# A change to a kernel

A Trainium2 kernel in raw Bass. Each change is traced through the code before it is run; then its result is given, and at the end why.

## The inputs

From the reference program:

~~~python
D_MODEL = 1024
BATCH = 1
SEQ = 512
DEPTH = 2
GRID_W = 64
CTX_LEN = 256
HEAD_DIM = 64
ROPE_BASE = 10000.0
NORM_EPS = 1e-6
NEG_INF = -1e30
F32 = jnp.float32
A_HEADS = 4
A_KV_HEADS = 2
A_GROUP = A_HEADS // A_KV_HEADS
A_WINDOW = 128
A_BLOCK = 128
B_HEADS = 4
B_QK_DIM = 64
B_V_DIM = 2 * B_QK_DIM
B_BLOCK = 128
C_HEADS = 4
C_QK_DIM = 32
C_V_DIM = 2 * C_QK_DIM
C_CHUNK = 128
A_Q = A_HEADS * HEAD_DIM
A_KV = A_KV_HEADS * HEAD_DIM
B_QK = B_HEADS * 2 * B_QK_DIM
B_V = B_HEADS * B_V_DIM
C_QK = C_HEADS * C_QK_DIM
C_V = C_HEADS * C_V_DIM
SPLIT_SIZES = (A_Q, A_KV, A_KV, B_QK, B_QK, B_V, C_QK, C_QK, C_V, C_V)
IN_WIDTH = sum(SPLIT_SIZES)
SPLIT_POINTS = tuple(int(s) for s in np.cumsum(SPLIT_SIZES)[:-1])
MIX_WIDTH = A_Q + B_V + C_V
D_FF = 2816
CONV_W = 3
N_MOD = 6
kernel_name = "hybrid_parallel_groups_diffusion_trunk"
_drawn_inputs = setup_inputs
def setup_inputs(seed: int = 0) -> dict:
    key = jax.random.key(seed)
    ks = jax.random.split(key, 20)
    nrm = lambda k, shape, s: jax.random.normal(k, shape, F32) * s
    gam = 1.0 - 2.0 ** (-5.0 - np.arange(C_HEADS))
    logit0 = jnp.asarray(np.log(gam / (1.0 - gam)).astype(np.float32))
    return {
        "x": nrm(ks[0], (BATCH, SEQ, D_MODEL), 1.0),
        "c": nrm(ks[1], (BATCH, D_MODEL), 1.0),
        "ctx": nrm(ks[2], (BATCH, CTX_LEN, D_MODEL), 1.0),
        "c_ctx": nrm(ks[3], (D_MODEL,), 1.0),
        "w_mod": nrm(ks[4], (DEPTH, D_MODEL, N_MOD * D_MODEL), D_MODEL ** -0.5),
        "b_mod": nrm(ks[5], (DEPTH, N_MOD * D_MODEL), 0.01),
        "norm1_g": 1.0 + nrm(ks[6], (DEPTH, D_MODEL), 0.01),
        "norm2_g": 1.0 + nrm(ks[7], (DEPTH, D_MODEL), 0.01),
        "w_in": nrm(ks[8], (DEPTH, D_MODEL, IN_WIDTH), D_MODEL ** -0.5),
        "w_out": nrm(ks[9], (DEPTH, MIX_WIDTH, D_MODEL), MIX_WIDTH ** -0.5),
        "attn_sink": nrm(ks[10], (DEPTH, A_HEADS), 0.5),
        "diff_lambda": nrm(ks[11], (DEPTH, 4, B_QK_DIM), 0.1),
        "diff_subln_g": 1.0 + nrm(ks[12], (DEPTH, B_V_DIM), 0.01),
        "ret_decay_logit": logit0[None, None, :] + nrm(ks[13], (DEPTH, 2, C_HEADS), 0.01),
        "w_up": nrm(ks[14], (DEPTH, D_MODEL, 2 * D_FF), D_MODEL ** -0.5),
        "conv_w": nrm(ks[15], (DEPTH, CONV_W, 2 * D_FF), CONV_W ** -0.5),
        "conv_b": nrm(ks[16], (DEPTH, 2 * D_FF), 0.01),
        "w_down": nrm(ks[17], (DEPTH, D_FF, D_MODEL), D_FF ** -0.5),
        "final_g": 1.0 + nrm(ks[18], (D_MODEL,), 0.01),
    }
def setup_inputs(seed=0):
    import zlib
    import numpy as np
    out = dict(_drawn_inputs(seed))
    spreads = {}
    factors = {'norm1_g': 7.457,
     'norm2_g': 5.979,
     'attn_sink': 8.0,
     'diff_subln_g': 22.355,
     'conv_b': 6.992,
     'final_g': 31.833}
    for name, (base, spread) in spreads.items():
        noise = np.random.default_rng([zlib.crc32(name.encode()), seed]).standard_normal(out[name].shape)
        drawn = base * np.exp(spread * noise) if base else spread * noise
        out[name] = __import__('jax').numpy.asarray(drawn.astype(out[name].dtype))
    for name, factor in factors.items():
        out[name] = (out[name] * factor).astype(out[name].dtype)
    return out
~~~

## The kernel

This version passes the check below. Parts that the changes do not touch are left out, as marked.

~~~python
from contextlib import ExitStack
import math
import numpy as np
import concourse.bass as bass
from concourse import mybir
F32 = mybir.dt.float32
F32R = mybir.dt.float32r
ACT = mybir.ActivationFunctionType
ALU = mybir.AluOpType
AXX = mybir.AxisListType.X
P = 128
D, KD8, LAT, CTX, LAYERS = 1024, 8, 512, 256, 2
TOK = LAT + CTX
EPS = 1e-6
GRID_W, ROPE_BASE = 64, 10000.0
FF, KH = 2816, 11
HD = 64
SCALE = HD ** -0.5
CQ = 32
T_KA, T_KB, T_KR, T_VA, T_GR, T_QA, T_QB, T_QR, N_IN = 0, 1, 5, 6, 13, 15, 17, 21, 22
N_KV = 13
V_A, V_B, V_C, V_G, V_W = 0, 128, 640, 896, 1152
SEGS = [("in_kv", N_KV, 8), ("in_q", N_IN - N_KV, 8), ("out", 8, 8),
        ("up0", 22, 8), ("down0", 8, KH), ("up1", 22, 8), ("down1", 8, KH)]
PER_LAYER = sum(n for _, n, _ in SEGS)
MODS = 48
# ... lines 27 to 30 left out
def constants():
# ... lines 32 to 45 left out
    cols = np.tile(np.arange(GRID_W, dtype=np.float32), LAT // GRID_W)
# ... lines 47 to 83 left out
def turn_groups(steps):
    groups, ends = [], []
    for s, (kind, h, *_) in enumerate(steps):
        if kind == "B":
            groups.append((s, 0, V_B + P * h, P, 256 + P * h))
        else:
            groups += [(s, c, V_A + HD * h, HD, HD * (2 * h + c)) for c in range(2)]
        ends.append(len(groups))
    return groups, ends
def trunk(nc, xin, cin, cbin, wk8, wk11, wmod, vin, finalg, lamin, kin, rin, out):
# ... lines 94 to 103 left out
    def groups_of(l, name):
        return [(0, LAT), (LAT, TOK)] if l == 0 or name == "in_kv" else [(0, LAT)]
    def in_sbuf(l, t):
        return seg_at[l, "in_kv"][0] + t + 1
    def tiles_of(l):
        return 6 if l == 0 else 4
    stack = ExitStack()
    with stack:
        def sb(name, cols, dt=F32, rows=P):
            return stack.enter_context(nc.sbuf_tensor(name, [rows, cols], dt))
        xT = sb("xT", KD8 * TOK)[:, :].rearrange("p (k t) -> p k t", k=KD8)
        with ExitStack() as own:
            hT = own.enter_context(nc.sbuf_tensor("hT", [P, 2 * KD8 * TOK], F32R))
        with ExitStack() as own:
            vtok = own.enter_context(nc.sbuf_tensor("vtok", [P, 6 * V_W], F32))
            hm = own.enter_context(nc.sbuf_tensor("attn_scratch", [P, 2 * KD8 * TOK - 6 * V_W], F32))
        hold = sb("hT_bytes", 2 * KD8 * TOK)
        with ExitStack() as own:
            gT = own.enter_context(nc.sbuf_tensor("gT", [P, 2 * KH * TOK], F32R))
        pTt = sb("pT", N_IN * TOK)
        raw = [sb(f"raw{j}", KH * P) for j in range(2)]
        wsp = [sb(f"wsplit{j}", 2 * KH * P, F32R) for j in range(2)]
        tm = sb("tmp", 2 * TOK + 2 * D)
# ... lines 127 to 144 left out
        rsd = sb("rsd", 16)
# ... lines 146 to 150 left out
        G = [stack.enter_context(nc.psum_tensor(f"G{j}", [P, 1024], F32)) for j in range(2)]
        X0 = stack.enter_context(nc.psum_tensor("X0", [P, 1024], F32))
        X1 = stack.enter_context(nc.psum_tensor("X1", [P, 1024], F32))
        hTv = hT[:, :].rearrange("p (s k t) -> p s k t", s=2, k=KD8)
        gTv = gT[:, :].rearrange("p (s k t) -> p s k t", s=2, k=KH)
# ... lines 156 to 161 left out
        WT = [hm[:, (4 + p) * TOK:(5 + p) * TOK] for p in range(2)]
# ... lines 163 to 171 left out
        sq, sacc = tm[:, 0:TOK], tm[:, TOK:2 * TOK]
        msv = msum[:, :].rearrange("p (m c) -> p m c", c=2)
        csv = csil[:, :].rearrange("p (k c) -> p k c", k=KD8)
        mvl = [modv[:, 96 * l:96 * l + 96].rearrange("p (m c) -> p m c", c=2) for l in range(LAYERS)]
        Avl = [Amul[:, 32 * l:32 * l + 32].rearrange("p (w k c) -> p w k c", w=2, k=KD8) for l in range(LAYERS)]
        rope = tm[:, 0:R_W]
        ident, ones = kc[:, K_ID:K_ID + P], kc[:, K_ONE:K_ONE + P]
        dg = pTt[:, (N_IN - 1) * TOK:N_IN * TOK]
        NB, LS, RC, ES = (sm[:, 72 * j:72 * j + 72] for j in range(4))
        def value_bank(i):
            return G[i] if i < 2 else (X1, G[0])[i % 2]
        order = [(l, name) for l in range(LAYERS) for name, _, _ in SEGS]
        FMT = [2, 3, 4, 5, 6, 7, 0, 1]
        def vecs(l, a, w):
            return vec[:, l * VL + a:l * VL + a + w]
        def sem(name):
            return stack.enter_context(nc.semaphore(name))
# ... lines 189 to 197 left out
        m_pe, m_dv = sem("first_shift_multiplied"), sem("first_scale_multiplied")
        c_ready = sem("c_silu_ready")
        cb_ready = sem("c_silu_spread")
        cb_landed = sem("c_spread_landed")
        modok = sem("modulation_ready")
        sqd, sqa, ssd, srt, dgd, rbd = (sem(x) for x in (
            "squares_ready", "squares_added", "sums_ready", "roots_ready", "diag_ready", "rstd_spread"))
        vsd, hid, hlo = sem("scaled_ready"), sem("operand_hi"), sem("operand_lo")
        accr = sem("conv_centre_ready")
        convl = sem("conv_left_added")
        silud, prodd, ghi, glo = sem("gate_silu"), sem("gated"), sem("gated_hi"), sem("gated_lo")
        dv = sem("vector_chain")
        tabs_a = sem("table_exps")
        start_a = sem("start_act")
        start_v = sem("start_vec")
# ... lines 213 to 216 left out
        L = []
        for l in range(LAYERS):
# ... lines 219 to 233 left out
            L.append(o)
        def unit_loop(eng, l, name, body, head=0, tail=0):
            cnt = seg_at[l, name][1]
            tail += (cnt - head - tail) % 2
            for r in range(head):
                body(r, 0)
            if cnt - head - tail:
                with eng.Fori(0, (cnt - head - tail) // 2) as i:
                    body(head, i)
                    body(head + 1, i)
            for r in range(cnt - tail, cnt):
                body(r, 0)
        def flat(ap):
            return ap.rearrange("p a t -> p (a t)")
        block = stack.enter_context(nc.Block())
        @block.sync
        def _(sp):
            def weights(l, name, head=0, tail=0):
                n0, cnt, k, a0 = seg_at[l, name]
                src = wk8 if k == 8 else wk11
                def load(r, i):
                    n = n0 + r
                    if n >= 2:
                        sp.wait_ge(w_lo, 2 * i + (n - 1))
                    row = src[a0 + r] if isinstance(i, int) else flat(
                        src[bass.ds(2 * i + (a0 + r), 1)].rearrange("o p c -> p o c"))
                    sp.dma_start(raw[n % 2][:, 0:k * P], row).then_inc(w_landed[n % 2], 16)
                unit_loop(sp, l, name, load, head=2 if n0 == 0 else 0)
            def mod(m, i=0):
                if m >= 2:
                    sp.wait_ge(m_used, 2 * i + (m - 1))
                row = wmod[m + 16] if isinstance(i, int) else flat(
                    wmod[bass.ds(2 * i + (m + 16), 1)].rearrange("o p c -> p o c"))
                sp.dma_start(mraw[m % 2][:, :], row).then_inc(m_landed[m % 2], 16)
# ... lines 268 to 278 left out
            for l in range(LAYERS):
                n0, cnt, _, a0 = seg_at[l, "in_kv"]
                if l == 0:
                    for r in range(4):
# ... lines 283 to 286 left out
                        if r >= 2:
                            sp.wait_ge(w_lo, r - 1)
                        sp.dma_start(raw[r % 2][:, 0:KD8 * P], wk8[a0 + r]).then_inc(w_landed[r % 2], 16)
                    with sp.Fori(0, (cnt - 5) // 2) as i:
                        for j in range(2):
# ... lines 292 to 300 left out
                    sp.wait_ge(w_lo, cnt - 2)
                    sp.dma_start(raw[(cnt - 1) % 2][:, 0:KD8 * P], wk8[a0 + cnt - 1]).then_inc(
                        w_landed[(cnt - 1) % 2], 16)
                else:
                    weights(l, "in_kv")
                n0, cnt, _, a0 = seg_at[l, "in_q"]
                for r in range(cnt):
                    n = n0 + r
                    if r == (6 if l == 0 else 0):
                        if l == 0:
                            sp.wait_ge(m_used, 36)
                        sp.wait_ge(hlo, 16 * l + 8)
                        sp.dma_start(rope, rin).then_inc(ropeld, 16)
                    sp.wait_ge(w_lo, n - 1)
                    sp.dma_start(raw[n % 2][:, 0:KD8 * P], wk8[a0 + r]).then_inc(w_landed[n % 2], 16)
                    if l == 0 and r < 4:
                        mod(28 + 2 * r)
                        mod(29 + 2 * r)
                weights(l, "out")
                for hf in range(2):
                    if l == 0:
                        if hf == 0:
                            sp.wait_ge(L[0].ml, 8)
                            sp.dma_start(cb[:, :, :].rearrange("p c k -> p (c k)"), cbin).then_inc(cb_landed, 16)
                        n0, cnt, _, a0 = seg_at[l, f"up{hf}"]
                        def pair_loads(i):
                            for j in range(2):
                                sp.wait_ge(w_lo, 2 * i + (n0 + j - 1))
                                sp.dma_start(raw[(n0 + j) % 2][:, 0:KD8 * P], flat(
                                    wk8[bass.ds(2 * i + (a0 + j), 1)].rearrange("o p c -> p o c"))
                                ).then_inc(w_landed[(n0 + j) % 2], 16)
# ... lines 332 to 341 left out
            for k in range(KD8):
                sp.wait_ge(fin, k + 1)
                sp.dma_start(out[:, k, :], pT[:, 8 + k, 0:LAT]).then_inc(stored, 16)
            sp.wait_ge(stored, 16 * KD8)
        @block.gpsimd
        def _(pool):
            def residue(l, name, r, i):
                n0, cnt, k, _ = seg_at[l, name]
                j = (n0 + r) % 2
                pool.wait_ge(w_hi, 2 * i + (n0 + r + 1))
                nc.gpsimd.tensor_tensor(wsp[j][:, KH * P:KH * P + k * P], raw[j][:, 0:k * P],
                                        wsp[j][:, 0:k * P].bitcast(F32), ALU.subtract).then_inc(w_lo, 1)
            def residues(l, name):
                unit_loop(pool, l, name, lambda r, i: residue(l, name, r, i))
            for l in range(LAYERS):
                o = L[l]
                residues(l, "in_kv")
                def rotate(i):
                    t, w = ROPED[i]
                    pool.wait_ge(ev, in_sbuf(l, t))
                    pool.wait_ge(ropeld, 16 * (l + 1))
                    if i >= 2:
                        pool.wait_ge(o.rdone, i - 1)
                    c = R_C64 if w == HD else R_C32
                    nc.gpsimd.tensor_tensor(ropeB[i % 2], pT[:, t, 0:LAT], rope[:, c:c + LAT],
                                            ALU.mult).then_inc(o.rcos, 1)
# ... lines 368 to 373 left out
                nt = tiles_of(l)
                pool.wait_ge(o.rdone, len(ROPED))
                pool.wait_ge(o.tab, 1)
                for j in range(nt):
                    if j >= 2:
                        pool.wait_ge(o.at, j - 1)
                    qj = pT[:, T_QR, j * P:(j + 1) * P]
                    nc.gpsimd.tensor_tensor(
# ... lines 382 to 385 left out
                    if j >= 2:
                        pool.wait_ge(o.y, j - 1)
                    for d in range(2):
                        nc.gpsimd.tensor_tensor(tm[:, 512 + 256 * (j % 2) + P * d:][:, 0:P], qj,
                                                qdec[:, d * P:(d + 1) * P], ALU.mult).then_inc(o.qd, 1)
                yg = ysb[:, 0:nt]
                def spread(c0, w):
                    return cst[:, c0:c0 + 4 * nt].rearrange("p (n h) -> p n h", h=4).unsqueeze(3).to_broadcast(
                        [P, nt, 4, w])
                pool.wait_ge(o.gd, 1)
                nc.gpsimd.tensor_tensor(yg, yg, spread(48, 64), ALU.subtract).then_inc(o.gp, 1)
                pool.wait_ge(o.gp, 1)
                nc.gpsimd.tensor_tensor(ysq[:, 0:nt], yg, yg, ALU.mult).then_inc(o.gp, 1)
                pool.wait_ge(o.gd, 2)
                nc.gpsimd.tensor_tensor(cst[:, 24:24 + 4 * nt], cst[:, 72:72 + 4 * nt], half[:, 0:4 * nt],
                                        ALU.pow).then_inc(o.gp, 1)
                pool.wait_ge(o.gp, 3)
                nc.gpsimd.tensor_tensor(yg, yg, spread(24, 64), ALU.mult).then_inc(o.gp, 1)
                pool.wait_ge(o.gp, 4)
                nc.gpsimd.tensor_tensor(mix[:, 0:nt, 768:1024], mix[:, 0:nt, 768:1024], vt[:, 0:nt, V_G:V_G + 256],
                                        ALU.mult).then_inc(o.gp, 1)
                pool.wait_ge(o.gd, 3)
                nc.gpsimd.tensor_tensor(cst[:, 0:4 * nt], ssb[:, 0:4 * nt], half[:, 0:4 * nt],
                                        ALU.pow).then_inc(o.gp, 1)
                pool.wait_ge(o.gp, 6)
                mb = mix[:, 0:nt, 256:768].rearrange("p n (h e) -> p n h e", h=4)
                nc.gpsimd.tensor_tensor(mb, mb, spread(0, P), ALU.mult).then_inc(o.gp, 1)
                for name in ("out", "up0", "down0", "up1", "down1"):
                    residues(l, name)
        @block.scalar
        def _(act):
            def split_hi(l, name, r, i=0):
                n0, cnt, k, _ = seg_at[l, name]
                if isinstance(i, int) and r >= cnt:
                    nxt = order[order.index((l, name)) + 1:][:1]
                    if nxt:
                        split_hi(*nxt[0], r - cnt)
                    return
                n = n0 + r
                act.wait_ge(w_landed[n % 2], 16 * i + 16 * (n // 2 + 1))
                if n >= 2:
                    act.wait_ge(used, 2 * i + (n - 1))
                nc.scalar.activation(wsp[n % 2][:, 0:k * P], raw[n % 2][:, 0:k * P], ACT.Copy).then_inc(w_hi, 1)
            def splits_only(l, name):
                unit_loop(act, l, name, lambda r, i: split_hi(l, name, r + 2, i), tail=2)
            def square(ni, k, width, kk=None):
                if isinstance(k, int) and k == 0:
                    nc.scalar.activation(sacc[:, 0:width], xT[:, 0, 0:width], ACT.Square).then_inc(sqd, 1)
                    return
                if not (isinstance(k, int) and k == 1):
                    act.wait_ge(sqa, 7 * ni + k - 1)
                nc.scalar.activation(sq[:, 0:width], flat(xT[:, bass.ds(k, 1), 0:width]), ACT.Square).then_inc(sqd, 1)
            def squares(l, name, ni, width):
                n0 = seg_at[l, name][0]
                def body(r, i):
                    act.wait_ge(used, 2 * i + (n0 + r + 1))
                    split_hi(l, name, r + 2, i)
                    act.wait_ge(ev, 2 * i + (n0 + r + 1))
                    square(ni, r if isinstance(i, int) else 2 * i + r, width)
                unit_loop(act, l, name, body, head=2, tail=2)
            def root(ni, nt):
                nc.scalar.activation(dummy[:, ni:ni + 1], eps[:, :], ACT.Sqrt)
                act.wait_ge(ssd, ni + 1)
                nc.scalar.activation(rsd[:, 0:nt], X1[:, 0:nt], ACT.Sqrt, bias=eps[:, 0:1],
                                     scale=1.0 / D).then_inc(srt, 1)
            def operand(ni, w, gr):
                for k in range(KD8):
                    act.wait_ge(vsd, 8 * ni + k + 1)
                    for g, (a, b) in enumerate(gr):
                        ins = nc.scalar.activation(hTv[:, 0, k, a:b], tm[:, (k % 2) * TOK + a:(k % 2) * TOK + b],
                                                   ACT.Identity, bias=mvl[ni // 2][:, 24 * w + k, g:g + 1])
                    ins.then_inc(hid, 1)
            act.wait_ge(c_landed, 32)
            nc.scalar.activation(csil[:, :], cs[:, :], ACT.Silu).then_inc(c_ready, 1)
            act.wait_ge(cb_landed, 16)
            nc.scalar.activation(cb[:, :, :], cb[:, :, :], ACT.Silu).then_inc(cb_ready, 1)
            act.wait_ge(x_landed, 16)
            for k in range(KD8):
# ... lines 464 to 469 left out
            for l in range(LAYERS):
# ... lines 471 to 476 left out
                def project(name, r, i):
                    n0 = seg_at[l, name][0]
                    width = groups_of(l, name)[-1][1]
                    t0 = 0 if name == "in_kv" else N_KV
                    act.wait_ge(used, 2 * i + (n0 + r + 1))
                    nc.scalar.activation(flat(pT[:, bass.ds(2 * i + (t0 + r), 1), 0:width]),
                                         G[(n0 + r) % 2][:, 0:width], ACT.Copy,
                                         scale=kc[:, K_SC + r:K_SC + r + 1] if t0 else 1.0).then_inc(ev, 1)
                    split_hi(l, name, r + 2, i)
                unit_loop(act, l, "in_kv", lambda r, i: project("in_kv", r, i), tail=2)
# ... lines 487 to 564 left out
                for hf in range(2):
# ... lines 566 to 568 left out
                    def pair(r, i):
                        for j in range(2):
                            act.wait_ge(used, 2 * i + (n0 + r + j + 1))
                            pr = g0 + r // 2
                            if pr:
                                act.wait_ge(glo if j == 0 else prodd, i + pr)
                            cw = vecs(l, CW, 176).rearrange("p (u w) -> p u w", w=4)[
                                :, bass.ds(2 * i + (hf * 22 + r + j), 1), :].rearrange("p a w -> p (a w)")
# ... lines 577 to 579 left out
                        act.wait_ge(ev, 2 * i + (n0 + r + 2))
                        nc.scalar.activation(accs[1][:, 0:width], accs[1][:, 0:width], ACT.Silu).then_inc(silud, 1)
                        act.wait_ge(prodd, i + (g0 + r // 2 + 1))
                        nc.scalar.activation(flat(gTv[:, 0, bass.ds(i + r // 2, 1), 0:width]), accs[0][:, 0:width],
                                             ACT.Copy).then_inc(ghi, 1)
                    pair(0, 0)
                    with act.Fori(0, KH - 2) as i:
# ... lines 587 to 590 left out
                    else:
                        act.wait_ge(glo, (2 * l + 2) * KH)
                        squares(l, down, 2 * l + 2, TOK if l == 0 else LAT)
            root(4, 4)
        @block.vector
        def _(dve):
            chain = [0]
            def link(ins):
                chain[0] += 1
                ins.then_inc(dv, 1)
                dve.wait_ge(dv, chain[0])
            def add_square(ni, k, width):
                dve.wait_ge(sqd, 8 * ni + k + 1)
                if isinstance(k, int) and k > 1 or not isinstance(k, int):
                    dve.wait_ge(sqa, 7 * ni + k - 1)
                nc.vector.tensor_tensor(sacc[:, 0:width], sacc[:, 0:width], sq[:, 0:width], ALU.add).then_inc(sqa, 1)
            def norm(ni, nt):
                dve.wait_ge(srt, ni + 1)
                link(nc.vector.reciprocal(rsd[:, 8:8 + nt], rsd[:, 0:nt]))
                nc.vector.tensor_tensor(dg[:, 0:nt * P].rearrange("p (t c) -> p t c", t=nt),
                                        ident.unsqueeze(1).to_broadcast([P, nt, P]),
                                        rsd[:, 8:8 + nt].unsqueeze(2).to_broadcast([P, nt, P]),
                                        ALU.mult).then_inc(dgd, 1)
            def operand(ni, w, gr):
                Av, mv = Avl[ni // 2], mvl[ni // 2]
                def slot(k):
                    return tm[:, (k % 2) * TOK:(k % 2 + 1) * TOK]
                def scaled(k):
                    if k >= 2:
                        dve.wait_ge(hlo, 8 * ni + k - 1)
                    for g, (a, b) in enumerate(gr):
                        ins = nc.vector.scalar_tensor_tensor(slot(k)[:, a:b], xT[:, k, a:b], Av[:, w, k, g:g + 1],
                                                             X0[:, a:b], ALU.mult, ALU.mult)
                    ins.then_inc(vsd, 1)
                dve.wait_ge(rbd, ni + 1)
                scaled(0)
                scaled(1)
                for k in range(KD8):
                    dve.wait_ge(hid, 8 * ni + k + 1)
                    for g, (a, b) in enumerate(gr):
                        ins = nc.vector.scalar_tensor_tensor(hTv[:, 1, k, a:b], slot(k)[:, a:b],
                                                             mv[:, 24 * w + k, g:g + 1],
                                                             hTv[:, 0, k, a:b].bitcast(F32), ALU.add, ALU.subtract)
                    ins.then_inc(hlo, 1)
                    if k + 2 < KD8:
                        scaled(k + 2)
            def scales(l, w, n):
                gv = vecs(l, N1 if w == 0 else N2, 16).rearrange("p (k c) -> p k c", c=2)
                link(nc.vector.scalar_tensor_tensor(Avl[l][:, w, :, 0:n], mvl[l][:, 24 * w + 8:24 * w + 16, 0:n], 1.0,
                                                    gv[:, :, 0:n], ALU.add, ALU.mult))
            def modulation(l, src, a, b, n=2):
                bm = vecs(l, BM, 96).rearrange("p (m c) -> p m c", c=2)
                link(nc.vector.tensor_tensor(mvl[l][:, a:b, 0:n], src, bm[:, a:b, 0:n], ALU.add))
            def mod(row, tile, n, done, before):
                for c in range(n):
                    if before is not None and c == 0:
                        dve.wait_ge(*before)
                    ins = nc.vector.scalar_tensor_tensor(
                        (X0, X1)[c][:, :], row, 1.0, cb[:, c, :], ALU.mult, ALU.mult,
                        accum_out=msv[:, bass.ds(tile, 1), c:c + 1].rearrange("p a c -> p (a c)"))
                ins.then_inc(done, 1)
            def ring_mod(m, i, n):
                dve.wait_ge(m_landed[m % 2], 16 * i + 16 * (m // 2 + 1))
                mod(mraw[m % 2][:, :], 2 * i + (m + 16), n, m_used, (m_used, 2 * i + m) if m else (m_dv, 8))
            def residual(l, name, gate, ni=None):
                n0, cnt, _, _ = seg_at[l, name]
                width = groups_of(l, name)[-1][1]
                def add(r, i):
                    dve.wait_ge(used, 2 * i + (n0 + r + 1))
                    m = 2 * i + r
                    for g, (a, b) in enumerate(groups_of(l, name)):
                        xk = flat(xT[:, bass.ds(m, 1), a:b])
                        ga = mvl[l][:, bass.ds(m + gate * 8, 1), g:g + 1].rearrange("p a c -> p (a c)")
                        ins = nc.vector.scalar_tensor_tensor(xk, G[(n0 + r) % 2][:, a:b], ga, xk, ALU.mult, ALU.add)
                    ins.then_inc(ev, 1)
                    if ni is not None and r >= 2:
                        add_square(ni, m - 1, width)
                unit_loop(dve, l, name, add, head=2)
                if ni is not None:
                    add_square(ni, 7, width)
            nc.vector.memset(eps[:, :], EPS).then_inc(start_v, 1)
            nc.vector.memset(half[:, :], -0.5).then_inc(start_v, 1)
            dve.wait_ge(v_landed, 48)
            for l in range(LAYERS):
                link(nc.vector.tensor_scalar(nsink[:, 4 * l:4 * l + 4], vecs(l, SK, 4), -1.0, None, ALU.mult))
            lv = mraw[0][:, 0:512].rearrange("p (a b c) -> p a b c", a=4, b=2)
# ... lines 677 to 685 left out
            dve.wait_ge(cb_ready, 1)
            for j in range(8):
                dve.wait_ge(m_first[j], 16)
                mod(first_mod[:, 2 * j + 1, :], 8 + j, 2, m_dv, (m_dv, j) if j else None)
                if j == 0:
                    dve.wait_ge(start_v, 3)
                else:
                    add_square(0, j, TOK)
            dve.wait_ge(start_a, 2)
            nc.vector.tensor_scalar(cst[:, 70:90], cst[:, 20:40], 1.0, None, ALU.add).then_inc(start_v, 1)
            lam_init = [0.8 - 0.6 * math.exp(-0.3 * l) for l in range(LAYERS)]
            for l in range(LAYERS):
                link(nc.vector.tensor_tensor(nlam[:, l:l + 1], cst[:, 45 + 2 * l:46 + 2 * l],
# ... lines 699 to 702 left out
            for l in range(LAYERS):
                o = L[l]
                if l == 0:
                    dve.wait_ge(m_pe, 1)
                    modulation(0, G[0][:, 0:16].rearrange("p (m c) -> p m c", c=2), 0, 8)
                    dve.wait_ge(m_dv, 8)
                    modulation(0, msv[:, 8:16], 8, 16)
                    scales(0, 0, 2)
# ... lines 711 to 722 left out
                for r in range(N_IN - N_KV):
                    for i in ROTARY_AT[l].get(r, []):
# ... lines 725 to 729 left out
                        nc.vector.tensor_tensor(ropeA[i % 2], X0[:, 512 * (i % 2):512 * (i % 2) + LAT],
                                                rope[:, c:c + LAT], ALU.mult).then_inc(o.rsin, 1)
                        dve.wait_ge(o.rsin, i + 1)
                        dve.wait_ge(o.rcos, i + 1)
# ... lines 734 to 832 left out
                for hf in range(2):
# ... lines 834 to 837 left out
                    with dve.Fori(0, KH) as i:
# ... lines 839 to 857 left out
                        nc.vector.tensor_tensor(flat(gTv[:, 1, bass.ds(i, 1), 0:width]), accs[0][:, 0:width],
                                                flat(gTv[:, 0, bass.ds(i, 1), 0:width]).bitcast(F32),
                                                ALU.subtract).then_inc(glo, 1)
                        if l == 0:
                            ring_mod(36 + 22 * hf, i, 2 - hf)
# ... lines 863 to 865 left out
                        modulation(1, msv[:, MODS:MODS + 26], 0, 26)
                        modulation(1, msv[:, MODS + 26:2 * MODS, 0:1], 26, MODS, 1)
                        scales(1, 0, 2)
                        scales(1, 1, 1)
                    residual(l, f"down{hf}", 5, ni=2 * l + 2 if hf else None)
            norm(4, 4)
            dve.wait_ge(rbd, 5)
            for k in range(KD8):
                nc.vector.scalar_tensor_tensor(pT[:, 8 + k, 0:LAT], xT[:, k, 0:LAT], fing[:, k:k + 1], X0[:, 0:LAT],
                                               ALU.mult, ALU.mult).then_inc(fin, 1)
        @block.tensor
        def _(pe):
            def norm(ni, nt):
                pe.wait_ge(sqa, 7 * ni + 7)
                for t in range(nt):
                    ins = nc.tensor.matmul(X1[:, t:t + 1], sacc[:, t * P:(t + 1) * P], ones[:, 0:1],
                                           start=True, stop=True)
                ins.then_inc(ssd, 1)
                pe.wait_ge(dgd, ni + 1)
                for a, b in ((0, LAT), (LAT, TOK))[:1 if nt == 4 else 2]:
                    ins = nc.tensor.matmul(X0[:, a:b], ones, dg[:, a:b], start=True, stop=True)
                ins.then_inc(rbd, 1)
            def multiply(l, name, r, i, rhs, gate=None, ks=None):
                n0, cnt, k, _ = seg_at[l, name]
                n = n0 + r
                pe.wait_ge(w_lo, 2 * i + (n + 1))
                if n >= 2:
                    pe.wait_ge(ev, 2 * i + (n - 1))
                gr = groups_of(l, name)
                ks = ks or list(range(k))
                for kn, kk in enumerate(ks):
                    if gate:
                        pe.wait_ge(gate[0], gate[1] + kn + 1)
                    for pi, (ws, xs) in enumerate(((0, 0), (0, 1), (1, 0))):
                        for a, b in gr:
                            ins = nc.tensor.matmul(G[n % 2][:, a:b], Wv[n % 2][ws][:, kk, :], rhs[:, xs, kk, a:b],
                                                   start=(kn == 0 and pi == 0), stop=(kn == k - 1 and pi == 2))
                ins.then_inc(used, 1)
            def segment(l, name, rhs, gate=None, ks=None):
                unit_loop(pe, l, name, lambda r, i: multiply(
                    l, name, r, i, rhs, gate if r == 0 and isinstance(i, int) else None, ks),
                    head=2 if gate else 0)
            pe.wait_ge(c_ready, 1)
            for j in range(8):
                pe.wait_ge(m_first[j], 16)
                wj = first_mod[:, 2 * j, :].rearrange("p (k m) -> p k m", k=KD8)
                for k in range(KD8):
                    ins = nc.tensor.matmul(G[0][:, 2 * j:2 * j + 2], wj[:, k, :], csv[:, k, :],
                                           start=(k == 0), stop=(k == KD8 - 1))
            ins.then_inc(m_pe, 1)
            for l in range(LAYERS):
                o = L[l]
                nt = tiles_of(l)
                norm(2 * l, 6)
                segment(l, "in_kv", hTv, (hlo, 16 * l))
                for r in range(N_IN - N_KV):
                    multiply(l, "in_q", r, 0, hTv)
                    for i in ROTARY_AT[l].get(r, []):
                        t, w = ROPED[i]
                        pe.wait_ge(ev, in_sbuf(l, t))
                        if i >= 2:
# ... lines 927 to 930 left out
                        nc.tensor.matmul(X0[:, 512 * (i % 2):512 * (i % 2) + LAT], kc[:, sw:sw + P], pT[:, t, 0:LAT],
                                         start=True, stop=True).then_inc(o.rot, 1)
                def turn_values(i):
                    v = VALUE_ORDER[i]
                    if i == 2:
                        pe.wait_ge(o.kd, 2)
                    if i >= 3:
                        pe.wait_ge(o.vc, i - 1 if i > 3 else 1)
                    for t in range(6 if v < 7 else nt):
                        ins = nc.tensor.transpose(value_bank(i)[:, t * P:(t + 1) * P],
                                                  pT[:, T_VA + v, t * P:(t + 1) * P], ident)
                    ins.then_inc(o.vt, 1)
# ... lines 943 to 950 left out
                pe.wait_ge(o.vc, 2)
                pe.wait_ge(o.rsin, len(ROPED))
                for i, (d, n, to, prev) in enumerate(STATE_CHAIN):
                    if i >= 4:
                        pe.wait_ge(o.st, i - 3)
                    nc.tensor.matmul((G[1] if i % 4 < 2 else X0)[:, 512 * (i % 2):512 * (i % 2) + 256],
                                     kdk[:, d, n, :], vt[:, n, V_C:V_C + 256], start=True, stop=True).then_inc(o.kv, 1)
                    if i + 2 < len(VALUE_ORDER):
                        turn_values(i + 2)
                pe.wait_ge(o.st, len(STATE_CHAIN))
                pe.wait_ge(o.rdone, len(ROPED))
                def ret_scores(j):
                    if j >= 2:
                        pe.wait_ge(o.ad, j - 1)
                    pe.wait_ge(o.qd, 3 * j + 1)
                    nc.tensor.matmul(X0[:, 512 * (j % 2):512 * (j % 2) + 512], pT[:, T_KR, j * P:(j + 1) * P],
                                     tm[:, 2048 + 512 * (j % 2):2560 + 512 * (j % 2)],
                                     start=True, stop=True).then_inc(o.at, 1)
# ... lines 969 to 987 left out
                def mix_values(t):
                    s, c, vcol, w, _ = groups[t]
                    keys = steps[s][4]
                    pe.wait_ge(o.te, t + 1)
                    if t >= 1:
                        pe.wait_ge(o.oe, t)
                    for i, kt in enumerate(keys):
                        ins = nc.tensor.matmul(X1[:, 0:w], WT[t % 2][:, i * P:(i + 1) * P], vt[:, kt, vcol:vcol + w],
                                               start=(i == 0), stop=(i == len(keys) - 1))
                    ins.then_inc(o.pv, 1)
# ... lines 998 to 1031 left out
                for i, f in enumerate(FMT):
                    if i >= 2:
                        pe.wait_ge(o.ml, i - 1)
                    if i == 1:
                        pe.wait_ge(o.oe, len(groups))
                    for t in range(nt):
                        ins = nc.tensor.transpose((X0, X1)[i % 2][:, t * P:(t + 1) * P], mix[:, t, f * P:(f + 1) * P], ident)
                    ins.then_inc(o.mt, 1)
                segment(l, "out", hTv, (o.ml, 0), FMT)
                norm(2 * l + 1, nt)
                for hf in range(2):
                    segment(l, f"up{hf}", hTv, (hlo, 16 * l + 8) if hf == 0 else None)
                    segment(l, f"down{hf}", gTv, (glo, (2 * l + hf) * KH))
            norm(4, 4)
ROPED = ([(T_KA, HD)] + [(T_KB + h, HD) for h in range(4)] + [(T_KR, CQ)]
         + [(T_QA, HD), (T_QA + 1, HD)] + [(T_QB + h, HD) for h in range(4)] + [(T_QR, CQ)])
ROTARY_AT = [{4: [0, 1, 2], 5: [3, 4, 5], 6: [6, 7], 7: [8, 9], 8: [10, 11, 12]},
             {1: [0, 1], 2: [2, 3], 3: [4, 5], 4: [6], 5: [7], 6: [8], 7: [9], 8: [10, 11, 12]}]
VALUE_ORDER = [5, 6, 0, 1, 2, 3, 4, 7, 8]
ATTN_SCALED = (T_QA, T_QA + 1, T_QB, T_QB + 1, T_QB + 2, T_QB + 3)
_F, _B = [4, 5, 0, 1, 2, 3], [5, 4, 3, 2, 1, 0]
STATE_CHAIN = []
for _i in range(5):
    STATE_CHAIN.append((0, _F[_i], _F[_i + 1], _F[_i] if _i else None))
    STATE_CHAIN.append((1, _B[_i], _B[_i + 1], _B[_i] if _i else None))
def kernel(**inputs):
# ... lines 1058 to 1066 left out
    def unit(w, rows, cols):
        return w[rows][:, cols].reshape(-1, 128, 128).transpose(1, 0, 2).reshape(128, -1)
# ... lines 1069 to 1073 left out
    def row_unit(m):
        return a["w_mod"][m // MODS][:, 128 * (m % MODS):128 * (m % MODS) + 128].T
# ... lines 1076 to 1079 left out
        full = slice(None)
# ... lines 1081 to 1084 left out
        for hf in range(2):
            rows = slice(KH * 128 * hf, KH * 128 * (hf + 1))
            k11 += [unit(a["w_down"][l], rows, slice(128 * m, 128 * m + 128)) for m in range(8)]
        def fm(v):
            return v.reshape(-1, 128).T
# ... lines 1090 to 1105 left out
    args = [nc.dram_tensor(f"in_{k}", v.shape, _mybir.dt.from_np(v.dtype), kind="ExternalInput").ap()
            for k, v in arrays.items()]
    args.append(nc.dram_tensor("out", (128, 8, 512), _mybir.dt.float32, kind="ExternalOutput").ap())
# ... lines 1109 to 1112 left out
~~~

## The check

Each version is built for the chip and then run in the instruction-level simulator with its race detector on. The run must end, and the outputs must be finite and agree with the reference within bounds. A version can fail by a data race, a semaphore race, a deadlock, NaN or inf, wrong values, a read of memory that it has not written, or a refusal by the build. The simulator fills memory that was never written with NaN and refuses most reads of bytes that still belong to an earlier tile.

## Change 1, to the kernel above

~~~diff
--- before.py
+++ after.py
@@ -177,7 +177,16 @@
         rope = tm[:, 0:R_W]
         ident, ones = kc[:, K_ID:K_ID + P], kc[:, K_ONE:K_ONE + P]
         dg = pTt[:, (N_IN - 1) * TOK:N_IN * TOK]
+        dg3 = pTt[:, (N_IN - 2) * TOK:(N_IN - 1) * TOK]
         NB, LS, RC, ES = (sm[:, 72 * j:72 * j + 72] for j in range(4))
+        def slot(k):
+            return (tm[:, 0:TOK], tm[:, TOK:2 * TOK], dg3)[k % 3]
+        def lo_done(ni, k):
+            if k in POOL_LO:
+                return plo, len(POOL_LO) * ni + POOL_LO.index(k) + 1
+            mine = [j for j in range(KD8) if j not in POOL_LO]
+            return hlo, len(mine) * ni + mine.index(k) + 1
+        diags = [0, 2, 4, 6, 7]
         def value_bank(i):
             return G[i] if i < 2 else (X1, G[0])[i % 2]
         order = [(l, name) for l in range(LAYERS) for name, _, _ in SEGS]
@@ -203,6 +212,7 @@
         sqd, sqa, ssd, srt, dgd, rbd = (sem(x) for x in (
             "squares_ready", "squares_added", "sums_ready", "roots_ready", "diag_ready", "rstd_spread"))
         vsd, hid, hlo = sem("scaled_ready"), sem("operand_hi"), sem("operand_lo")
+        plo, full = sem("operand_lo_pool"), sem("operand_full")
         accr = sem("conv_centre_ready")
         convl = sem("conv_left_added")
         silud, prodd, ghi, glo = sem("gate_silu"), sem("gated"), sem("gated_hi"), sem("gated_lo")
@@ -309,7 +319,8 @@
                     if r == (6 if l == 0 else 0):
                         if l == 0:
                             sp.wait_ge(m_used, 36)
-                        sp.wait_ge(hlo, 16 * l + 8)
+                        for k in (POOL_LO[-1], KD8 - 1):
+                            sp.wait_ge(*lo_done(2 * l, k))
                         sp.dma_start(rope, rin).then_inc(ropeld, 16)
                     sp.wait_ge(w_lo, n - 1)
                     sp.dma_start(raw[n % 2][:, 0:KD8 * P], wk8[a0 + r]).then_inc(w_landed[n % 2], 16)
@@ -351,11 +362,19 @@
                 pool.wait_ge(w_hi, 2 * i + (n0 + r + 1))
                 nc.gpsimd.tensor_tensor(wsp[j][:, KH * P:KH * P + k * P], raw[j][:, 0:k * P],
                                         wsp[j][:, 0:k * P].bitcast(F32), ALU.subtract).then_inc(w_lo, 1)
-            def residues(l, name):
-                unit_loop(pool, l, name, lambda r, i: residue(l, name, r, i))
+            def residues(l, name, ni=None):
+                def body(r, i):
+                    residue(l, name, r, i)
+                    if ni is not None and r == 1 and isinstance(i, int):
+                        width = groups_of(l, name)[-1][1]
+                        for k in POOL_LO:
+                            pool.wait_ge(hid, 8 * ni + k + 1)
+                            nc.gpsimd.tensor_tensor(hTv[:, 1, k, 0:width], slot(k)[:, 0:width],
+                                                    hTv[:, 0, k, 0:width].bitcast(F32), ALU.subtract).then_inc(plo, 1)
+                unit_loop(pool, l, name, body, head=2 if ni is not None else 0)
             for l in range(LAYERS):
                 o = L[l]
-                residues(l, "in_kv")
+                residues(l, "in_kv", 2 * l)
                 def rotate(i):
                     t, w = ROPED[i]
                     pool.wait_ge(ev, in_sbuf(l, t))
@@ -411,7 +430,7 @@
                 mb = mix[:, 0:nt, 256:768].rearrange("p n (h e) -> p n h e", h=4)
                 nc.gpsimd.tensor_tensor(mb, mb, spread(0, P), ALU.mult).then_inc(o.gp, 1)
                 for name in ("out", "up0", "down0", "up1", "down1"):
-                    residues(l, name)
+                    residues(l, name, 2 * l + 1 if name == "up0" else None)
         @block.scalar
         def _(act):
             def split_hi(l, name, r, i=0):
@@ -433,7 +452,7 @@
                     nc.scalar.activation(sacc[:, 0:width], xT[:, 0, 0:width], ACT.Square).then_inc(sqd, 1)
                     return
                 if not (isinstance(k, int) and k == 1):
-                    act.wait_ge(sqa, 7 * ni + k - 1)
+                    act.wait_ge(sqa, 6 * ni + k - 1)
                 nc.scalar.activation(sq[:, 0:width], flat(xT[:, bass.ds(k, 1), 0:width]), ACT.Square).then_inc(sqd, 1)
             def squares(l, name, ni, width):
                 n0 = seg_at[l, name][0]
@@ -449,11 +468,17 @@
                 nc.scalar.activation(rsd[:, 0:nt], X1[:, 0:nt], ACT.Sqrt, bias=eps[:, 0:1],
                                      scale=1.0 / D).then_inc(srt, 1)
             def operand(ni, w, gr):
+                width = gr[-1][1]
                 for k in range(KD8):
                     act.wait_ge(vsd, 8 * ni + k + 1)
+                    mine = k in POOL_LO
                     for g, (a, b) in enumerate(gr):
-                        ins = nc.scalar.activation(hTv[:, 0, k, a:b], tm[:, (k % 2) * TOK + a:(k % 2) * TOK + b],
+                        ins = nc.scalar.activation(slot(k)[:, a:b] if mine else hTv[:, 0, k, a:b], slot(k)[:, a:b],
                                                    ACT.Identity, bias=mvl[ni // 2][:, 24 * w + k, g:g + 1])
+                    if mine:
+                        ins.then_inc(full, 1)
+                        act.wait_ge(full, len(POOL_LO) * ni + POOL_LO.index(k) + 1)
+                        ins = nc.scalar.activation(hTv[:, 0, k, 0:width], slot(k)[:, 0:width], ACT.Copy)
                     ins.then_inc(hid, 1)
             act.wait_ge(c_landed, 32)
             nc.scalar.activation(csil[:, :], cs[:, :], ACT.Silu).then_inc(c_ready, 1)
@@ -602,36 +627,37 @@
             def add_square(ni, k, width):
                 dve.wait_ge(sqd, 8 * ni + k + 1)
                 if isinstance(k, int) and k > 1 or not isinstance(k, int):
-                    dve.wait_ge(sqa, 7 * ni + k - 1)
+                    dve.wait_ge(sqa, 6 * ni + k - 1)
                 nc.vector.tensor_tensor(sacc[:, 0:width], sacc[:, 0:width], sq[:, 0:width], ALU.add).then_inc(sqa, 1)
             def norm(ni, nt):
                 dve.wait_ge(srt, ni + 1)
                 link(nc.vector.reciprocal(rsd[:, 8:8 + nt], rsd[:, 0:nt]))
-                nc.vector.tensor_tensor(dg[:, 0:nt * P].rearrange("p (t c) -> p t c", t=nt),
-                                        ident.unsqueeze(1).to_broadcast([P, nt, P]),
-                                        rsd[:, 8:8 + nt].unsqueeze(2).to_broadcast([P, nt, P]),
-                                        ALU.mult).then_inc(dgd, 1)
+                for t0, t1 in ((0, 4), (4, 6))[:1 if nt == 4 else 2]:
+                    nc.vector.tensor_tensor(dg[:, t0 * P:t1 * P].rearrange("p (t c) -> p t c", t=t1 - t0),
+                                            ident.unsqueeze(1).to_broadcast([P, t1 - t0, P]),
+                                            rsd[:, 8 + t0:8 + t1].unsqueeze(2).to_broadcast([P, t1 - t0, P]),
+                                            ALU.mult).then_inc(dgd, 1)
             def operand(ni, w, gr):
                 Av, mv = Avl[ni // 2], mvl[ni // 2]
-                def slot(k):
-                    return tm[:, (k % 2) * TOK:(k % 2 + 1) * TOK]
                 def scaled(k):
-                    if k >= 2:
-                        dve.wait_ge(hlo, 8 * ni + k - 1)
+                    if k >= 3:
+                        dve.wait_ge(*lo_done(ni, k - 3))
                     for g, (a, b) in enumerate(gr):
+                        if k == 0:
+                            dve.wait_ge(rbd, diags[ni] + g + 1)
                         ins = nc.vector.scalar_tensor_tensor(slot(k)[:, a:b], xT[:, k, a:b], Av[:, w, k, g:g + 1],
                                                              X0[:, a:b], ALU.mult, ALU.mult)
                     ins.then_inc(vsd, 1)
-                dve.wait_ge(rbd, ni + 1)
                 scaled(0)
                 scaled(1)
                 for k in range(KD8):
-                    dve.wait_ge(hid, 8 * ni + k + 1)
-                    for g, (a, b) in enumerate(gr):
-                        ins = nc.vector.scalar_tensor_tensor(hTv[:, 1, k, a:b], slot(k)[:, a:b],
-                                                             mv[:, 24 * w + k, g:g + 1],
-                                                             hTv[:, 0, k, a:b].bitcast(F32), ALU.add, ALU.subtract)
-                    ins.then_inc(hlo, 1)
+                    if k not in POOL_LO:
+                        dve.wait_ge(hid, 8 * ni + k + 1)
+                        for g, (a, b) in enumerate(gr):
+                            ins = nc.vector.scalar_tensor_tensor(hTv[:, 1, k, a:b], slot(k)[:, a:b],
+                                                                 mv[:, 24 * w + k, g:g + 1],
+                                                                 hTv[:, 0, k, a:b].bitcast(F32), ALU.add, ALU.subtract)
+                        ins.then_inc(hlo, 1)
                     if k + 2 < KD8:
                         scaled(k + 2)
             def scales(l, w, n):
@@ -656,18 +682,16 @@
                 n0, cnt, _, _ = seg_at[l, name]
                 width = groups_of(l, name)[-1][1]
                 def add(r, i):
+                    m = 2 * i + r
+                    if ni is not None and r >= 2:
+                        add_square(ni, m - 1, width)
                     dve.wait_ge(used, 2 * i + (n0 + r + 1))
-                    m = 2 * i + r
                     for g, (a, b) in enumerate(groups_of(l, name)):
                         xk = flat(xT[:, bass.ds(m, 1), a:b])
                         ga = mvl[l][:, bass.ds(m + gate * 8, 1), g:g + 1].rearrange("p a c -> p (a c)")
                         ins = nc.vector.scalar_tensor_tensor(xk, G[(n0 + r) % 2][:, a:b], ga, xk, ALU.mult, ALU.add)
                     ins.then_inc(ev, 1)
-                    if ni is not None and r >= 2:
-                        add_square(ni, m - 1, width)
                 unit_loop(dve, l, name, add, head=2)
-                if ni is not None:
-                    add_square(ni, 7, width)
             nc.vector.memset(eps[:, :], EPS).then_inc(start_v, 1)
             nc.vector.memset(half[:, :], -0.5).then_inc(start_v, 1)
             dve.wait_ge(v_landed, 48)
@@ -689,7 +713,7 @@
                 mod(first_mod[:, 2 * j + 1, :], 8 + j, 2, m_dv, (m_dv, j) if j else None)
                 if j == 0:
                     dve.wait_ge(start_v, 3)
-                else:
+                elif j < 7:
                     add_square(0, j, TOK)
             dve.wait_ge(start_a, 2)
             nc.vector.tensor_scalar(cst[:, 70:90], cst[:, 20:40], 1.0, None, ALU.add).then_inc(start_v, 1)
@@ -869,22 +893,24 @@
                         scales(1, 1, 1)
                     residual(l, f"down{hf}", 5, ni=2 * l + 2 if hf else None)
             norm(4, 4)
-            dve.wait_ge(rbd, 5)
+            dve.wait_ge(rbd, diags[4] + 1)
             for k in range(KD8):
                 nc.vector.scalar_tensor_tensor(pT[:, 8 + k, 0:LAT], xT[:, k, 0:LAT], fing[:, k:k + 1], X0[:, 0:LAT],
                                                ALU.mult, ALU.mult).then_inc(fin, 1)
         @block.tensor
         def _(pe):
             def norm(ni, nt):
-                pe.wait_ge(sqa, 7 * ni + 7)
-                for t in range(nt):
-                    ins = nc.tensor.matmul(X1[:, t:t + 1], sacc[:, t * P:(t + 1) * P], ones[:, 0:1],
-                                           start=True, stop=True)
+                pe.wait_ge(sqa, 6 * ni + 6)
+                for part, src in enumerate((sacc, sq)):
+                    if part:
+                        pe.wait_ge(sqd, 8 * ni + 8)
+                    for t in range(nt):
+                        ins = nc.tensor.matmul(X1[:, t:t + 1], src[:, t * P:(t + 1) * P], ones[:, 0:1],
+                                               start=(part == 0 and t == 0), stop=(part == 1 and t == nt - 1))
                 ins.then_inc(ssd, 1)
-                pe.wait_ge(dgd, ni + 1)
-                for a, b in ((0, LAT), (LAT, TOK))[:1 if nt == 4 else 2]:
-                    ins = nc.tensor.matmul(X0[:, a:b], ones, dg[:, a:b], start=True, stop=True)
-                ins.then_inc(rbd, 1)
+                for g, (a, b) in enumerate(((0, LAT), (LAT, TOK))[:1 if nt == 4 else 2]):
+                    pe.wait_ge(dgd, diags[ni] + g + 1)
+                    nc.tensor.matmul(X0[:, a:b], ones, dg[:, a:b], start=True, stop=True).then_inc(rbd, 1)
             def multiply(l, name, r, i, rhs, gate=None, ks=None):
                 n0, cnt, k, _ = seg_at[l, name]
                 n = n0 + r
@@ -895,7 +921,7 @@
                 ks = ks or list(range(k))
                 for kn, kk in enumerate(ks):
                     if gate:
-                        pe.wait_ge(gate[0], gate[1] + kn + 1)
+                        pe.wait_ge(*gate(kn))
                     for pi, (ws, xs) in enumerate(((0, 0), (0, 1), (1, 0))):
                         for a, b in gr:
                             ins = nc.tensor.matmul(G[n % 2][:, a:b], Wv[n % 2][ws][:, kk, :], rhs[:, xs, kk, a:b],
@@ -913,11 +939,12 @@
                     ins = nc.tensor.matmul(G[0][:, 2 * j:2 * j + 2], wj[:, k, :], csv[:, k, :],
                                            start=(k == 0), stop=(k == KD8 - 1))
             ins.then_inc(m_pe, 1)
+            pe.wait_ge(m_dv, 8)
             for l in range(LAYERS):
                 o = L[l]
                 nt = tiles_of(l)
                 norm(2 * l, 6)
-                segment(l, "in_kv", hTv, (hlo, 16 * l))
+                segment(l, "in_kv", hTv, lambda k: lo_done(2 * l, k))
                 for r in range(N_IN - N_KV):
                     multiply(l, "in_q", r, 0, hTv)
                     for i in ROTARY_AT[l].get(r, []):
@@ -1037,17 +1064,18 @@
                     for t in range(nt):
                         ins = nc.tensor.transpose((X0, X1)[i % 2][:, t * P:(t + 1) * P], mix[:, t, f * P:(f + 1) * P], ident)
                     ins.then_inc(o.mt, 1)
-                segment(l, "out", hTv, (o.ml, 0), FMT)
+                segment(l, "out", hTv, lambda k: (o.ml, k + 1), FMT)
                 norm(2 * l + 1, nt)
                 for hf in range(2):
-                    segment(l, f"up{hf}", hTv, (hlo, 16 * l + 8) if hf == 0 else None)
-                    segment(l, f"down{hf}", gTv, (glo, (2 * l + hf) * KH))
+                    segment(l, f"up{hf}", hTv, (lambda k: lo_done(2 * l + 1, k)) if hf == 0 else None)
+                    segment(l, f"down{hf}", gTv, lambda k: (glo, (2 * l + hf) * KH + k + 1))
             norm(4, 4)
 ROPED = ([(T_KA, HD)] + [(T_KB + h, HD) for h in range(4)] + [(T_KR, CQ)]
          + [(T_QA, HD), (T_QA + 1, HD)] + [(T_QB + h, HD) for h in range(4)] + [(T_QR, CQ)])
 ROTARY_AT = [{4: [0, 1, 2], 5: [3, 4, 5], 6: [6, 7], 7: [8, 9], 8: [10, 11, 12]},
              {1: [0, 1], 2: [2, 3], 3: [4, 5], 4: [6], 5: [7], 6: [8], 7: [9], 8: [10, 11, 12]}]
 VALUE_ORDER = [5, 6, 0, 1, 2, 3, 4, 7, 8]
+POOL_LO = [1, 3, 5]
 ATTN_SCALED = (T_QA, T_QA + 1, T_QB, T_QB + 1, T_QB + 2, T_QB + 3)
 _F, _B = [4, 5, 0, 1, 2, 3], [5, 4, 3, 2, 1, 0]
 STATE_CHAIN = []
~~~

### Trace

1. Hunks in order.
   - Setup: `dg3` (pT tile 20), `slot` over three places, `lo_done`, `diags`, semaphores `plo` and `full`.
   - Sync: the rope load waits on `plo` and `hlo`.
   - Pool: low parts for k = 1, 3, 5, placed after residue r = 1.
   - ACT: `sqa` constant 7 to 6; `operand` has an in-place step for Pool's k.
   - DVE: six adds per norm, `dg` in two pieces, `scaled` over three slots, `add_square` moved ahead of the residual add.
   - PE: `norm` sums `sacc` and `sq` in X1, X0 is spread per group, `gate` becomes a function, `m_dv` wait added.

2. Square counts. In `residual`, head=2 and three loop trips give m = 2..7, so `add_square(ni, m - 1)` runs k = 1..6: six `sqa` per norm. At start-up `elif j < 7` also gives six. Square k=7 waits `6 * ni + 6`, so add 6 has finished with `sq`. Add k waits sqd 8ni+k+1 and sqa 6ni+k-1. For ni=2, k=1: sqd 18, sqa 12, the total of two norms. Consistent.

3. Can moving `add_square` earlier deadlock? The add for m-1 needs square m-1, which needs `ev` of unit m-1, already issued on DVE. Before that square ACT runs `split_hi(r + 2)` for unit m+1, which needs `used` up to unit m-1 and the weight load, whose w_lo comes from an earlier residue. PE needs only `ev` of unit m-2 for unit m. No cycle.

4. X1 sums. Six columns lie in bank 0. `start=(part == 0 and t == 0)`: t=0 clears the bank's bits, and t=1..5 find them clear and overwrite. Part 1 finds all set and adds. The Trainium skill on PSUM states exactly this: clearing covers the bank on the written quadrants, and later writes overwrite or accumulate per bit. All outputs have 128 partitions, so every quadrant is covered. Part 0 waits sqa 6ni+6, part 1 sqd 8ni+8; `ssd` is on the last matmul.

5. Does X1 still conflict with DVE's `mod` output at start-up? The add for j=7 is gone, so the `sqa` count that PE waits for no longer follows the j=7 `mod`. `pe.wait_ge(m_dv, 8)` precedes the loop; the eighth increment comes after that X1 write. It closes. For ni=2 the adds follow the ring mods in DVE's FIFO, and X1's last mod belongs to up0, with many waits after it.

6. `diags`: norms have 6, 6, 6, 4, 4 tiles, so 2, 2, 2, 1, 1 increments of `dgd` and `rbd`; prefixes 0, 2, 4, 6, 7. The final wait is rbd 8, the total. DVE group 0 reads X0 columns 0:512 (bank 0) while PE may write 512:768 (bank 1): different banks. Group 1 waits for the second `rbd`. `dg` pieces 0:512 and 512:768 are disjoint.

7. Slots: k = 0,3,6 in tm low, 1,4,7 in tm second, 2,5 in `dg3`. `scaled(3)` waits hlo 5ni+1 (k=0). `scaled(4)` waits plo 3ni+1 (k=1). `scaled(5)` waits hlo 5ni+2, `scaled(6)` plo 3ni+2, `scaled(7)` hlo 5ni+3 (k=4). The low part of k is the last reader of its slot, after ACT's read through `hid`. scaled(0) and scaled(1) overwrite `sacc` and `sq` after `rbd`, later in PE's in-order matmuls than the sums that read them.

8. ACT for k=1: Identity in place into the slot, `full` to 3ni+1, the wait, then Copy into hT, then `hid`. The read after write on one engine is guarded. Pool waits hid 8ni+2, then subtracts: slot minus hi, bias already included. Operands are all SBUF, legal for GpSimd, with the same F32R output and bitcast form as `residue`. Values equal the old formula.

9. Pool placement: does k=1 depend on something behind it? Pool needs w_hi for units 0 and 1. For up0 and for layer 1 in_kv, `squares` with r = 6, 7 calls `split_hi` into the next segment, before `root` and `operand`, so both are available. Layer 0's first two splits are in omitted ACT lines; their place relative to `operand` is not shown. If placed after it, ACT would wait for vsd 5, DVE for plo 1 and Pool for w_hi 1. Nothing printed shows that order. Sync loads units 0 and 1 without waiting for Pool.

10. `dg3` bytes. pT and gT both have 22*768 columns and gT's scope is closed just before pT, so tile 20 is apparently gT low k=9. At ni=2, down1 reads gT on PE, and `scaled(2)` follows rbd from the later PE norm. At ni=1, attention's query reads on PE also precede. Later writers: in_q r=7 writes tile 20 after `used`, and up writes gT after up0's `used`; unit 0 of the gated segment waited for all eight `lo_done`. At ni=0, the printed m_pe 1 and m_dv 8 waits put any first-modulation reads earlier. Closed.

11. Rope load over tm: plo 6l+3 covers k = 1, 3, 5 and hlo 10l+5 covers the rest. hT low tiles written by Pool follow PE's older reads via rbd, vsd and hid. The removed `hlo, 16 * l` waits are all replaced in the printed lines; PE's gates use `lo_done`, and `(o.ml, k + 1)` and `(glo, ... + k + 1)`, these two with the former values. Lambdas are called at once, so `l` and `hf` are current. `plo` has only Pool incrementing it, `full` only ACT, so no wait can be met by another producer. `full` in `kernel` is a local of another function.

12. Weighing. Every count and reuse that is printed closes. The riskiest new access is `scaled(2)` into `dg3`, closed by `dve.wait_ge(rbd, diags[ni] + g + 1)` before it and the eight PE `lo_done` waits after it. The residual doubt is the unprinted layer-0 split order. The forecast is a pass.

Verdict before the run: it passes the check (chance of passing: 83 in 100).

### Result

The version passed the check.

## Why change 1 passed

A near version failed with a data race:

~~~text
PsumBankConflict: PSUM bank conflict (core 0): PE WRITE(X1) and the earlier DVE WRITE(X1) both use PSUM bank 6, partitions 0-31, and nothing orders them: the earlier instruction is DVE instruction #33 and engine PE is only synchronized with DVE instructions through #31.
[cut]
~~~

From that version to this one:

~~~diff
--- before.py
+++ after.py
@@ -907,5 +907,5 @@
                     for t in range(nt):
                         ins = nc.tensor.matmul(X1[:, t:t + 1], src[:, t * P:(t + 1) * P], ones[:, 0:1],
-                                               start=(part == 0), stop=(part == 1))
+                                               start=(part == 0 and t == 0), stop=(part == 1 and t == nt - 1))
                 ins.then_inc(ssd, 1)
                 for g, (a, b) in enumerate(((0, LAT), (LAT, TOK))[:1 if nt == 4 else 2]):
@@ -940,4 +940,5 @@
                                            start=(k == 0), stop=(k == KD8 - 1))
             ins.then_inc(m_pe, 1)
+            pe.wait_ge(m_dv, 8)
             for l in range(LAYERS):
                 o = L[l]
~~~

The riskiest place was the ordering of PE's first write to X1 against the start-up `mod` writes there. The old kernel made seven adds per norm, and PE waited `7 * ni + 7`. `add_square(0, 7)` followed the j=7 `mod` in DVE's order, so the seventh `sqa` came after that X1 write.

Now `elif j < 7` drops that add and PE waits only `6 * ni + 6`. The sixth `sqa` belongs to the add at j=6, and two `mod` instructions follow it on DVE: X0, then X1. The near version's message fits this count: PE synchronized through DVE #31, conflict with #33. That #31 is the j=6 add and #33 the j=7 X1 write is likely; the message numbers the instructions but does not quote their lines.

`pe.wait_ge(m_dv, 8)` closes it. `mod` attaches `done` to its last instruction, the X1 one, so the eighth increment is that write's completion. The other hunk changes only accumulation flags and orders nothing; by the rule in step 4, the near version's `start=(part == 0)` would also have lost part 0 in every column but the last, a second fault that the printed message does not report.

The deciding rule comes from the message: two engines may not touch one PSUM bank and partitions unordered. The Trainium skill's PSUM page agrees, and says the chip raises an error for such a collision. The near version on a chip: not run.

The trace in hindsight. Step 5 decided it: it named the loss of the j=7 add and the `m_dv` wait that replaces its ordering. Step 12, however, ranked `scaled(2)` into `dg3` as the riskiest access, while the near version's run points to the place in step 5.

Step 9 left open the place of layer 0's first two splits, in left-out lines; the pass settles that no hang arises there in the simulator. Step 10 rested partly on an unprinted allocation for the first modulation reads at ni=0; the simulator reported no race on those bytes.

To carry over. When a change removes the last instruction behind a semaphore count, check which earlier writes on that engine the old final increment also ordered, and find the wait that now covers them. Here that was the j=7 `mod` write to X1, covered by `m_dv` reaching 8.
